# A change to a kernel

A Trainium2 kernel in raw Bass. Each change is traced through the code before it is run; then its result is given, and at the end why.

## The inputs

From the reference program:

~~~python
D_MODEL = 1024
BATCH = 1
SEQ = 256
DEPTH = 2
LRU_WIDTH = 512
LRU_BLOCKS = 8
LRU_BLOCK = LRU_WIDTH // LRU_BLOCKS
LRU_C = 8.0
CONV_WIDTH = 4
RWKV_HEADS = 8
RWKV_HEAD = 64
RWKV_WIDTH = RWKV_HEADS * RWKV_HEAD
W_LORA = 64
A_LORA = 64
G_LORA = 128
LN_X_EPS = 1e-5 * RWKV_HEAD
MLSTM_HEADS = 8
MLSTM_HEAD = 128
MLSTM_WIDTH = MLSTM_HEADS * MLSTM_HEAD
MLSTM_CHUNK = 128
D_FF = 2816
N_EXPERTS = 8
TOP_K = 2
EXPERT_BLOCK = 256
RMS_EPS = 1e-6
EVEN_IN = 2 * LRU_WIDTH + 3 * RWKV_WIDTH + W_LORA + A_LORA + G_LORA
ODD_IN = 2 * MLSTM_WIDTH + 2 * MLSTM_HEADS
kernel_name = 'hybrid_rglru_rwkv7_mlstm_moe'
~~~

The reference program's inputs, by name, type and shape:

~~~text
x: float32 [1, 256, 1024]
l0_norm_mix: float32 [1024]
l0_w_in: float32 [1024, 2816]
l0_conv_w: float32 [4, 512]
l0_conv_b: float32 [512]
l0_gate_a_w: float32 [8, 64, 64]
l0_gate_a_b: float32 [512]
l0_gate_x_w: float32 [8, 64, 64]
l0_gate_x_b: float32 [512]
l0_lru_lambda: float32 [512]
l0_shift_mu: float32 [1792]
l0_w0: float32 [512]
l0_w_up: float32 [64, 512]
l0_a0: float32 [512]
l0_a_up: float32 [64, 512]
l0_g_up: float32 [128, 512]
l0_k_k: float32 [512]
l0_k_a: float32 [512]
l0_r_k: float32 [8, 64]
l0_ln_x_w: float32 [512]
l0_ln_x_b: float32 [512]
l0_w_out: float32 [1024, 1024]
l0_norm_ffn: float32 [1024]
l0_ffn_w1: float32 [1024, 2816]
l0_ffn_w3: float32 [1024, 2816]
l0_ffn_w2: float32 [2816, 1024]
l1_norm_mix: float32 [1024]
l1_w_in: float32 [1024, 2064]
l1_conv_w: float32 [4, 1024]
l1_conv_b: float32 [1024]
l1_wq: float32 [8, 128, 128]
l1_wk: float32 [8, 128, 128]
l1_wv: float32 [8, 128, 128]
l1_ig_b: float32 [8]
l1_fg_b: float32 [8]
l1_mh_norm_w: float32 [1024]
l1_w_out: float32 [1024, 1024]
l1_norm_ffn: float32 [1024]
l1_router: float32 [1024, 8]
l1_moe_w1: float32 [8, 1024, 2816]
l1_moe_w3: float32 [8, 1024, 2816]
l1_moe_w2: float32 [8, 2816, 1024]
final_norm: float32 [1024]
~~~

## The kernel

This version passes the check below. Parts that the changes do not touch are left out, as marked.

~~~python
from contextlib import ExitStack
import numpy as np
import concourse.bass as bass
from concourse import mybir
ALU = mybir.AluOpType
ACT = mybir.ActivationFunctionType
AX = mybir.AxisListType
F32 = mybir.dt.float32
I32 = mybir.dt.int32
U32 = mybir.dt.uint32
U8 = mybir.dt.uint8
P = 128
T = 256
D = 1024
KD = D // P
CH = T // P
F = 2816
NF = F // P
RS = NF // 2
NPAIR = NF // 2
ND = KD // 2
NPROD = 7
STARTS = 7
P1, P6, P5, P7, P4, P2, P3 = range(1, NPROD + 1)
E = 8
HD = 64
L = 64
NC = T // L
LV = 6
DECAY = float(np.exp(-0.5))
SLOTS = 96
PASSES = -(-T // SLOTS)
HALF = F // 2
QN = HALF // 4
NB = QN // 32
STAGES = 2 * E
UNITS = STAGES * KD
PAIRED = E * NB
USLOTS = 10
OVER_SLOTS = 6
DSLOTS = 8
OVER_PAIRS = 6
# ... lines 43 to 48 stand in the diff
for _name, _n in [("l0_norm_mix", 8), ("l0_conv_w", 16), ("l0_conv_b", 4), ("l0_gate_a_b", 4),
                  ("l0_gate_x_b", 4), ("l0_lru_lambda", 4), ("l0_shift_mu", 14), ("l0_w0", 4),
                  ("l0_a0", 4), ("l0_k_k", 4), ("l0_k_a", 4), ("l0_r_k", 4), ("l0_ln_x_w", 4),
                  ("l0_ln_x_b", 4), ("l0_norm_ffn", 8), ("l1_norm_mix", 8), ("l1_conv_w", 32),
                  ("l1_conv_b", 8), ("l1_mh_norm_w", 8), ("l1_norm_ffn", 8), ("moe_norm", 8)]:
    VECS[_name] = NV
    NV += _n
EPS, MEAN_D, ONES, BLK, IDENT, BLKM, SU, FLOOR, IOTA, ROWS = [2 * (i > 0) + P * (i - (i > 0)) for i in range(10)]
MASKS, LOW, EYE = ROWS + P, ROWS + 2 * P, ROWS + 2 * P + (LV - 1) * L
MEANS, PICK = EYE + L, EYE + L + 32
TOK, QUARTER, EVEN, ODD = [PICK + 32 + i for i in (0, 2, 4, 5)]
RANKS, FIRST_KEY, SHORT, CAPS = [PICK + 40 + E * i for i in range(4)]
ROWS_LAST = PICK + 40 + 4 * E
NCONST = ROWS_LAST + P
def constants():
    s, t = np.arange(P)[:, None], np.arange(P)[None, :]
    c = np.zeros((P, NCONST), np.float32)
    c[:, IDENT:IDENT + P] = s == t
    c[:, BLK:BLK + P] = s // HD == t // HD
    c[:, ONES:ONES + P] = 1.0
    c[:, MEAN_D:MEAN_D + P] = 1.0 / D
    c[:, BLKM:BLKM + P] = (s // HD == t // HD) / HD
    c[:, SU:SU + P] = s < t
    c[:, FLOOR:FLOOR + P] = np.where(s <= t, 0.0, 1000.0)
    c[:, IOTA:IOTA + P] = t
    c[:, ROWS:ROWS + P] = np.concatenate([np.arange(32), np.arange(64, 96), np.arange(32, 64), np.arange(32, 64)])
    c[:, ROWS_LAST:ROWS_LAST + P] = np.concatenate([np.arange(32), np.arange(64, 96), np.arange(32), np.arange(64, 96)])
    c[:, RANKS:RANKS + E] = ORDER
    c[:, FIRST_KEY:FIRST_KEY + E] = [100000.0] + list(range(1, E))
    c[:, SHORT:SHORT + E] = [32.0 * (p in SMALL) for p in range(E)]
    c[:, CAPS:CAPS + E] = [SMALL_CAP if p in SMALL else SLOTS for p in range(E)]
    c[:, MEANS + 8] = 1.0 / D
    c[:, PICK:PICK + 32] = s % 32 == np.arange(32)[None, :]
    p = np.arange(P)
    c[:, TOK], c[:, TOK + 1] = p + 1, p + 1 + P
    c[:, QUARTER] = p // 32 - 4
    c[:, EVEN], c[:, ODD] = (p // 32) % 2 == 0, (p // 32) % 2 == 1
    c[:, EPS] = 1e-6
    c[:, EPS + 1] = 1e-5 * HD
    s, t = s % L, np.arange(L)[None, :]
    c[:, MASKS:MASKS + L] = s < t
    c[:, MASKS + L:MASKS + 2 * L] = s <= t
    c[:, EYE:EYE + L] = s == t
    low = np.zeros((P, LV, L), np.float32)
    for lv in range(LV):
        b = 1 << lv
        low[:, lv] = (s // (2 * b) == t // (2 * b)) & ((s // b) % 2 == 1) & ((t // b) % 2 == 0)
    c[:, LOW:LOW + (LV - 1) * L] = low[:, 1:].reshape(P, (LV - 1) * L)
    first = np.concatenate([(s // 2 == t // 2) & (s % 2 == 0) & (t % 2 == 1), low[:, 0] > 0], 1).astype(np.uint8)
    return c, first
def hybrid_rglru_rwkv7_mlstm_moe(nc, A, out):
    ctx = ExitStack()
    with ctx:
        def sb(name, shape, dt=F32):
            return ctx.enter_context(nc.sbuf_tensor(name, shape, dt))
        def sem(name):
            return ctx.enter_context(nc.semaphore(name))
        REG = RS * D
        W = sb("W", [P, 3 * REG + D])
        RA, RB, RC = 0, REG, 2 * REG
        x = sb("x", [P, KD, T])
        xn = sb("xn", [P, KD, T])
        SN = 12900
        SLOT9, PAIR4, PAIR5, PAIR6 = 12640, 8544, 10592, 6496
        S = sb("S", [P, SLOT9 + 8 * QN])
        cf = sb("cf", [P, NCONST])
# ... lines 115 to 118 left out
        ps = ctx.enter_context(nc.psum_tensor("ps", [P, 8, 512], F32))
# ... lines 120 to 297 left out
        dve_seq, act_seq, filled = sem("dve_seq"), sem("act_seq"), sem("filled")
# ... lines 299 to 341 left out
        oh_done, ohg_done, sgt_done, sg_out = [sem(n) for n in ("oh_done", "ohg_done", "sgt_done", "sg_out")]
        m_u, m_silu, m_hid, m_ht, m_d, m_yout, m_sc, m_add, m_gather, m_xg = [sem(n) for n in
            ("m_u", "m_silu", "m_hid", "m_ht", "m_d", "m_yout", "m_sc", "m_add", "m_gather", "m_xg")]
# ... lines 345 to 411 left out
        def _(sp):
# ... lines 413 to 425 left out
                sp.dma_start(f13[p % 3], A["ffn13"][p * P:(p + 1) * P, :].rearrange("p (w k n) -> p w k n", w=2, k=KD)).then_inc(in_f13[p % 3], 16)
            def load2(d):
                sp.dma_start(f2[d], A["ffn2"][d * P:(d + 1) * P, :].rearrange("p (h i n) -> p h i n", h=2, i=NPAIR)).then_inc(in_f2[d], 16)
            sp.wait_ge(y_lru, 1)
            sp.wait_ge(y_done, 4)
            for p in range(3):
                load13(p)
            sp.wait_ge(wo_done, 4)
            load2(0)
            for p in range(3, NPAIR):
                if p == 3:
                    sp.wait_ge(up_done, 2)
                else:
                    sp.wait_ge(prod, prods(p - 3, NPROD))
                load13(p)
            sp.wait_ge(prod, prods(8, NPROD))
            load2(1)
            sp.wait_ge(prod, prods(9, NPROD))
            load2(2)
            w = A["l1_w_in"].rearrange("(k p) n -> p k n", p=P)
            sp.wait_ge(prod, prods(NPAIR, NPROD))
            sp.dma_start(wxm, w[:, :, 0:D]).then_inc(in_xm, 16)
            sp.dma_start(wgt, A["wgt"].rearrange("p (k n) -> p k n", k=KD)).then_inc(in_rt, 16)
            sp.wait_ge(prod, prods(NPAIR + 1, NPROD))
            load2(3)
            sp.wait_ge(prod, prods(NPAIR + 2, NPROD))
            sp.dma_start(wqkv, A["wqkv"].rearrange("p (a h n) -> p a h n", a=3, h=8)).then_inc(in_qkv, 16)
            sp.wait_ge(prod, prods(NPAIR + 3, NPROD))
            sp.dma_start(wz, w[:, :, D:2 * D]).then_inc(in_z, 16)
            sp.dma_start(wrt, A["wrt"].rearrange("p (k e) -> p k e", k=KD)).then_inc(in_wrt, 16)
            sp.wait_ge(row_m, 1)
            sp.dma_start(m_rows, row[:, 2, :]).then_inc(in_m, 16)
            sp.wait_ge(in_m, IM0 + 16)
            for h in range(8):
                sp.dma_start(m_all[:, h, :], m_rows[h:h + 1, :].broadcast_to([P, T])).then_inc(in_m, 16)
            u13 = A["moe13"].rearrange("(u p) n -> u p n", p=P)
            u2 = A["moe2"].rearrange("(u p) n -> u p n", p=P)
            expert = {}
            def read_experts():
                for p in range(1, E):
                    expert[p] = sp.value_load(chosen_expert[0:1, p:p + 1], min_val=1, max_val=E - 1)
            def chosen_rows(src, p, i, n):
                at = sp.snap(expert[p] * n + i, min_val=n, max_val=E * n - 1)
                return src[bass.ds(at, 1)].rearrange("u p n -> (u p) n")
            def load_u(n, u):
                p, i = divmod(u, 2 * KD)
                src = chosen_rows(u13, p, i, 2 * KD) if p else u13[u]
                sp.dma_start(w13[unit_slot(n, u)], src.rearrange("p (w q n) -> p w q n", w=2, q=4)).then_inc(in_u[unit_slot(n, u)], 16)
            def load_d(n, v):
                p, i = divmod(v, NB)
                src = chosen_rows(u2, p, i, NB) if p else u2[v]
                sp.dma_start(w2t[pair_slot(n, v)], src).then_inc(in_d[pair_slot(n, v)], 16)
            def refill_unit(n, u):
                ahead = OVER_SLOTS if n else USLOTS
                if u + ahead < UNITS:
                    sp.wait_ge(m_u, UNITS * n + u + 1)
                    load_u(n, u + ahead)
            def refill_up(n, g):
                for k in range(KD):
                    refill_unit(n, g * KD + k)
            def refill_down(n, pair):
                ahead = OVER_PAIRS if n else DSLOTS
                if pair + ahead < PAIRED:
                    sp.wait_ge(m_d, PAIRED * n + pair + 1)
                    load_d(n, pair + ahead)
            def first_refills():
# ... lines 492 to 498 stand in the diff
                            if NB * e + p + DSLOTS < NB * (E - 1):
                                refill_down(0, NB * e + p)
                for pair in range(NB * (E - 1) - DSLOTS, PAIRED - DSLOTS):
                    refill_down(0, pair)
                sp.wait_ge(m_u, LAST + 1)
                sp.dma_start(wrow, A["wf"].broadcast_to([P, D])).then_inc(in_wf, 16)
            def refills(n):
                refill_up(n, 0)
                for e in range(E):
                    refill_up(n, 2 * e + 1)
                    for p in range(5):
                        refill_down(n, NB * e + p)
                    if e < E - 1:
                        refill_up(n, 2 * e + 2)
                    for p in range(5, NB):
                        refill_down(n, NB * e + p)
            load_u(0, 9)
            load_d(0, 3)
            sp.wait_ge(p1, 4)
            sp.dma_start(wo1, A["l1_w_out"].rearrange("(k p) n -> p k n", p=P)).then_inc(in_wo1, 16)
            sp.wait_ge(p1, 8)
            for i in (4, 5, 6, 7):
                load_u(0, i)
            sp.wait_ge(nd_done, 8)
            for i in range(4):
                load_u(0, i)
            load_d(0, 5)
            sp.wait_ge(wo1_part, WP0 + 1)
            load_u(0, 8)
            sp.wait_ge(wo1_part, WP0 + 2)
            load_d(0, 0)
            sp.wait_ge(y1_done, 8)
            load_d(0, 4)
            sp.wait_ge(wo_done, 8)
            load_d(0, 1)
            load_d(0, 2)
            sp.wait_ge(tk_done, 4)
            sp.wait_ge(mean_done, 4)
            load_d(0, 7)
            sp.wait_ge(flag_done, 1)
            over = sp.value_load(flag[0:1, 0:1], min_val=0, max_val=1)
            read_experts()
            first_refills()
            with sp.If(over != 0):
                sp.wait_ge(in_wf, WF0 + 16)
                for n in range(1, PASSES):
                    read_experts()
                    sp.wait_ge(m_u, UNITS * n)
                    for i in range(OVER_SLOTS):
                        load_u(n, i)
                    sp.wait_ge(m_d, NB * E * n)
                    for v in range(OVER_PAIRS):
                        load_d(n, v)
                    if n == 1:
                        sp.wait_ge(m_add, adds(1, 0))
                        sp.wait_ge(pool_io, 16 * CH)
                        for c in range(CH):
                            sp.dma_start(xback[:, c, :], x_rows[P * c:P * (c + 1), :]).then_inc(in_xr, 16)
                    refills(n)
                sp.wait_ge(m_u, UNITS * PASSES)
                sp.dma_start(wrow, A["wf"].broadcast_to([P, D])).then_inc(in_wf, 16)
            for c, i in ((0, 0), (0, 1), (1, 0), (1, 1)):
                sp.wait_ge(xn_done, 3 * KD + 4 + 2 * c + i + 1)
                sp.dma_start(out[c * P:(c + 1) * P, 512 * i:512 * (i + 1)], xtok[:, c, 512 * i:512 * (i + 1)]).then_inc(stored, 16)
            sp.wait_ge(stored, 16 * 4)
# ... lines 564 to 596 left out
        def _(pe):
# ... lines 598 to 1014 left out
                    channels(2 * i + 3)
                ins = project_out(wo1, range(4, KD), range(2 * i, 2 * i + 2))
                if i in (1, 2):
                    ins.then_inc(wo1_part, 1)
            pe.wait_ge(wrt_done, 1)
            for turn, (square, k) in enumerate([(0, k) for k in range(6)] + [(1, k) for k in range(6)] + [(0, 6), (0, 7), (1, 6), (1, 7)]):
                g = slice(32 * (turn % 4), 32 * (turn % 4) + 32)
                if square:
                    pe.wait_ge(sq_done, 3 * KD + k + 1)
                    ins = mm(ps[g, 0, 0:T], con(MEANS, n=32), sq2[:, k, :], turn < 4, turn >= 12)
                else:
                    pe.wait_ge(res_done, 16 + max(k + 1, 2))
                    ins = mm(ps[g, 0, 0:T], wrt[:, k, :], x[:, k, :], turn < 4, turn >= 12)
            ins.then_inc(mean_done, 1)
            def tokens(i):
                for c in range(CH):
                    for k in range(4):
                        ins = nc.tensor.transpose(ps[:, 4 + 2 * i + c, k * P:(k + 1) * P], x[:, 4 * i + k, c * P:(c + 1) * P], con(IDENT))
                    ins.then_inc(tk_done, 1)
            tokens(0)
            pe.wait_ge(parts_out, 1)
            for c in range(CH):
                ins = mm(ps[:, 1, 16 * c:16 * c + 16], parts[:, c * P:(c + 1) * P], con(PICK, n=16), True, True)
            ins.then_inc(lg_done, 1)
            tokens(1)
            turning(3, 0, 2, True)
            pe.wait_ge(sel_done, 1)
            mm(ps[:, 0, 16:24], con(SU), rt[:, 12, :], True, True)
            mm(ps[:, 0, 24:32], con(ONES), rt[:, 12, :], True, False)
            mm(ps[:, 0, 24:32], con(SU), rt[:, 13, :], False, True).then_inc(pos_done, 1)
            pe.wait_ge(tk_out, 1)
            mm(ps[:, 4, 0:8], con(ONES), rt[:, 12, :], True, False)
            mm(ps[:, 4, 0:8], con(ONES), rt[:, 13, :], False, True).then_inc(count_done, 1)
            def gather_first(j):
                if j == 0:
                    pe.wait_ge(oh_done, 1)
                    pe.wait_ge(tk_out, 4)
                if j >= 2:
                    pe.wait_ge(m_xg, j - 1)
                for k in (2 * j, 2 * j + 1):
                    for c in range(CH):
                        ins = mm(ps[:, 6 + j % 2, (k % 2) * SLOTS:(k % 2 + 1) * SLOTS],
                                 xtok[:, c, k * P:(k + 1) * P], OH[:, c, 0, :], c == 0, c == 1)
                ins.then_inc(m_gather, 1)
            def gather(n, i):
                e0, e1 = GATHERS[i]
                pe.wait_ge(oh_done, 2 * n + (1 if i == 0 else 2))
                if n:
                    pe.wait_ge(xs_done, XS0 + 2 * CH)
                o, w = (e1 - e0) * SLOTS, KD * n * len(GATHERS)
                for k in range(KD):
                    if i == 0:
                        bank, at = k // 2, (k % 2) * o
                    else:
                        bank, at = 6 + k % 2, 0
                        if k >= 2:
                            pe.wait_ge(m_xg, xgs(n) + 4 + 8 * (i - 1) + k - 1)
                        elif i == 2:
                            pe.wait_ge(m_xg, xgs(n) + 12)
                        else:
                            pe.wait_ge(sg_out, sgs(n) + 3 + k)
                    for c in range(CH):
                        rows = xsc[:, c, :].rearrange("p (m k) -> p k m", k=KD)[:, k, :] if i else xsc[:, c, k * P:(k + 1) * P]
                        ins = mm(ps[:, bank, at:at + o], rows,
                                 OH[:, c, e0:e1, :].rearrange("p e s -> p (e s)"), c == 0, c == 1)
                    if i or k % 2:
# ... lines 1081 to 1086 stand in the diff
                ins.then_inc(rr_done, 1)
            def scatter_matrices(n):
                pe.wait_ge(ohg_done, n + 1)
                if n == 0:
                    for c in range(CH):
                        ins = nc.tensor.transpose(ps[:, 7, T + c * P:T + (c + 1) * P], OHg[:, E - 1, c, :], con(IDENT))
                    ins.then_inc(sgt_done, 1)
                    return
                for i in range(4):
                    if i >= 2:
                        pe.wait_ge(sg_out, sgs(n) + i - 1)
                    for u in range(2):
                        for c in range(CH):
                            ins = nc.tensor.transpose(ps[:, 6 + i % 2, u * T + c * P:u * T + (c + 1) * P], OHg[:, 2 * i + u, c, :], con(IDENT))
                    ins.then_inc(sgt_done, 1)
            def scatter(n, e, c):
                if n == 0 and e < E - 1:
                    if c == 0:
                        pe.wait_ge(m_yout, e + 1)
                        pe.wait_ge(sel_made, e + 1)
                    else:
                        pe.wait_ge(m_add, adds(0, e) + 2)
                    t = slice(c * P, (c + 1) * P)
                    for i in range(2):
                        ins = mm(ps[:, 6 + i, :], slot_sel[0][half(i), t], ye[half(i), 0:512], True, e in SMALL, skip_group_check=True)
                        if e in SMALL:
                            ins.then_inc(m_sc, 1)
                    for odd in range(2) if e not in SMALL else ():
                        for i in range(2):
                            ins = mm(ps[:, 6 + i, T * odd:T * odd + T], slot_sel[1 + odd][half(i), t], ye[half(i), 512:768], False, odd == 1, skip_group_check=True)
                            if odd:
                                ins.then_inc(m_sc, 1)
                    return
                if n == 0:
                    if c == 0:
                        pe.wait_ge(m_hid, hids(0, STAGES))
                        pe.wait_ge(m_yout, E)
                    for i in range(2):
                        h = half(i)
                        mm(ps[:, 2 * c + i, :], SG[h, E - 2, c * P:(c + 1) * P], ye[h, 0:512], True, True).then_inc(m_sc, 1)
                    return
                if e == E - 1:
                    pe.wait_ge(m_add, adds(n, e))
                elif c == 0:
                    pe.wait_ge(m_yout, yts(n) + e + 1)
                pe.wait_ge(m_hid, hids(n, min(2 * e + 3, STAGES - 1)) + 1 + c)
                for i in range(2):
                    if e == E - 1 and c == 0:
                        pe.wait_ge(m_yout, yts(n) + e + i + 1)
                        pe.wait_ge(y_half, YH0 + 2 * n + i - 1)
                    ins = mm(ps[:, 2 * c + i, :], SG[:, e, c * P:(c + 1) * P], ye[:, 512 * i:512 * (i + 1)], True, True)
                    if i or e == E - 1:
                        ins.then_inc(m_sc, 1)
            def up(n, g):
                e = g // 2
                if g >= 4 and g % 2 == 0 and n:
                    pe.wait_ge(m_add, adds(n, e - 1))
                if n == 0 and g == 0:
                    pe.wait_ge(count_out, 1)
                if n == 0 and g >= 2 and g % 2 == 0:
                    pe.wait_ge(xg_done, XG0 + e)
                if n and g in (0, 2, 8):
                    pe.wait_ge(m_xg, xgs(n) + {0: 4, 2: 12, 8: 20}[g])
                before = (n, g - 1) if g else (n - 1, STAGES - 1)
                for k in range(KD):
                    u = g * KD + k
                    pe.wait_ge(in_u[unit_slot(n, u)], unit_in(n, u))
                    rows = xg_over[:, e] if n else xg[:, (e + 1) % 2]
                    if n == 0 and g == 0:
                        pe.wait_ge(m_xg, k // 2 + 1)
                    for t in tiles(n, g):
                        if k == 0 and (n or g):
                            pe.wait_ge(m_hid, hids(*before) + (tiles(*before).index(t) + 1 if t in tiles(*before) else 0))
                        for w in range(2):
                            for q in range(4):
                                ins = mm(ps[32 * q:32 * q + 32, 2 * t + w, 0:QN], rows[:, k, 32 * t:32 * t + 32],
                                         w13[unit_slot(n, u)][:, w, q, :], k == 0, k == KD - 1)
# ... lines 1164 to 1169 stand in the diff
                        down(0, e2, p)
            def down(n, e, p):
                if p == 0:
                    pe.wait_ge(m_ht, hids(n, 2 * e + 1))
                    if n or e:
                        pe.wait_ge(m_yout, yts(n) + e)
                    if n == 0 and e:
                        pe.wait_ge(m_add, adds(0, e))
                    if n == 0 and e == 0:
                        pe.wait_ge(ix_done, IX0 + 1)
                        pe.wait_ge(sg_out, 1)
                if p == 5:
                    pe.wait_ge(m_ht, hids(n, 2 * e + 2))
                v = NB * e + p
                pe.wait_ge(in_d[pair_slot(n, v)], pair_in(n, v))
                w2p = w2t[pair_slot(n, v)].rearrange("p (u n) -> p u n", u=2)
                for turn in range(2 if n == 0 and e in SMALL else 3):
                    if turn == 2 and n == 0 and e < E - 1:
                        for u in range(2):
                            h, b = divmod(2 * p + u, NB)
                            for g in range(4):
                                ins = mm(ps[32 * g:32 * g + 32, 7, 0:T], hidT[:, h, 1, 32 * b:32 * b + 32], w2p[:, u, T * g:T * (g + 1)],
                                         p == 0 and u == 0, p == NB - 1 and u == 1, skip_group_check=True)
                        continue
                    for g in range(4):
                        i, odd = divmod(g, 2)
                        u, t = (odd, 1) if turn == 2 else (turn, 2 * odd)
                        h, b = divmod(2 * p + u, NB)
                        ins = mm(ps[32 * g:32 * g + 32, 6 + turn // 2, :], hidT[:, h, t, 32 * b:32 * b + 32],
                                 w2p[:, u, 512 * i:512 * (i + 1)], p == 0 and turn != 1, p == NB - 1 and turn != 0,
# ... lines 1200 to 1207 stand in the diff
                    down(0, E - 1, p)
                for c in range(CH):
                    scatter(0, E - 1, c)
            def experts(n):
                gather(n, 0)
                up(n, 0)
                scatter_matrices(n)
                gather(n, 1)
                up(n, 1)
                gather(n, 2)
                pe.wait_ge(m_xg, xgs(n) + 20)
                for p in range(5):
                    down(n, 0, p)
                for e in range(E):
                    if e < E - 1:
                        up(n, 2 * e + 2)
                    for p in range(5, NB):
                        down(n, e, p)
                    if e < E - 1:
                        up(n, 2 * e + 3)
                        for p in range(5):
                            down(n, e + 1, p)
                            if p in (1, 2):
                                scatter(n, e, p - 1)
                for c in range(CH):
                    scatter(n, E - 1, c)
            turning(3, 0, 1, True)
            gather_first(0)
            gather_first(1)
            up(0, 0)
            pe.wait_ge(flag_done, 1)
            over = pe.value_load(flag[0:1, 0:1], min_val=0, max_val=1)
            first_experts()
            with pe.If(over != 0):
                for n in range(1, PASSES):
                    pe.wait_ge(m_add, adds(n, 0))
                    experts(n)
        @block.scalar
        def _(act):
            n = [0]
            def step(ins):
                n[0] += 1
                ins.then_inc(act_seq, 1)
                act.wait_ge(act_seq, n[0])
            A_ = nc.scalar.activation
            act.dma_start(vec[:, :], A["vecs"]).then_inc(in_con, 16)
            act.dma_start(cf[:, 0:ONES], A["cf"][:, 0:ONES]).then_inc(in_con, 16)
            act.dma_start(lm[:, :], A["lm"]).then_inc(in_late, 16)
            act.dma_start(gb[:, :], A["gb"]).then_inc(in_late, 16)
            def norm_squares(ready, squares=xn):
                for k in range(KD):
                    ready(k)
                    A_(squares[:, k, :], x[:, k, :], ACT.Square).then_inc(sq_done, 1)
            def norm_root(i, bank):
                A_(misc[:, 86:87], con(EPS, n=1), ACT.Sqrt)
                act.wait_ge(mean_done, i + 1)
                if i:
                    act.wait_ge(xn_done, KD * min(i, 3))
                A_(rs[:, :], ps[:, bank, 0:T], ACT.Sqrt, bias=con(EPS, n=1)).then_inc(root_done, 1)
            norm_squares(lambda k: act.wait_ge((in_x, in_x2)[k // 4], 16))
            act.wait_ge(in_con, 32)
            norm_root(0, 4)
            step(A_(SPM, vec[:, VECS["l0_lru_lambda"]:VECS["l0_lru_lambda"] + 4], ACT.Abs))
            A_(SPM, SPM, ACT.Exp, scale=-1.0).then_inc(lam_exp, 1)
            def shifted(i):
                act.wait_ge(proj, i + 1)
# ... lines 1274 to 1441 left out
            def gathered(n, i):
                e0, e1 = GATHERS[i]
                for k in range(KD):
# ... lines 1445 to 1451 left out
                    if i or k % 2:
                        ins.then_inc(m_xg, 1)
            def scatter_matrices(n):
                for i in range(4):
                    act.wait_ge(sgt_done, sgs(n) + i + 1)
                    A_(SG[:, 2 * i:2 * i + 2, :].rearrange("p e t -> p (e t)"), ps[:, 6 + i % 2, :], ACT.Copy).then_inc(sg_out, 1)
# ... lines 1458 to 1481 left out
            def experts(n):
# ... lines 1483 to 1485 left out
                if n:
                    scatter_matrices(n)
# ... lines 1488 to 1527 left out
        def _(dve):
# ... lines 1529 to 1972 left out
            dve.wait_ge(pos_done, 1)
            step(V.tensor_tensor(rt[:, 14:16, :], rt[:, 14:16, :], ps[:, 0, 16:32].rearrange("p (c e) -> p c e", c=CH), ALU.add))
            def gather_matrices(es, scaled):
                for e in es:
                    for c in range(CH):
                        if scaled:
                            ins = V.tensor_scalar(OH[:, c, e, :], con(IOTA, n=SLOTS), rt[:, 14 + c, e:e + 1], rt[:, 6, 4 + c:5 + c], ALU.is_equal, ALU.mult)
                        else:
                            ins = V.tensor_scalar(OH[:, c, e, :], con(IOTA, n=SLOTS), rt[:, 14 + c, e:e + 1], None, ALU.is_equal)
                ins.then_inc(oh_done, 1)
            def row_matrices(es):
                for e in es:
                    for c in range(CH):
                        ins = V.tensor_scalar(OH[:, c, e, :], con(IOTA, n=SLOTS), rt[:, 14 + c, e:e + 1], con(TOK + c, n=1), ALU.is_equal, ALU.mult)
                return ins
            def scatter_rows(es, order):
                for e in es:
                    for c in range(CH):
                        ins = V.tensor_scalar(OHg[:, e, c, :], con(order), rt[:, 14 + c, e:e + 1], rt[:, 8 + c, e:e + 1], ALU.is_equal, ALU.mult)
                ins.then_inc(ohg_done, 1)
            gather_matrices(range(0, 1), True)
            def across(v):
                return v.unsqueeze(1).broadcast_to([P, E, E])
            V.tensor_copy(old4[:, 0:2, :], rt[:, 14:16, :])
            V.tensor_copy(old4[:, 3, :], iota8)
            dve.wait_ge(count_done, 1)
            step(V.tensor_copy(old4[:, 2, :], ps[:, 4, 0:8]), count_out)
            step(V.scalar_tensor_tensor(key, old4[:, 2, :], float(E), con(FIRST_KEY, n=E), ALU.mult, ALU.add))
            step(V.tensor_tensor(less, across(key), key.unsqueeze(2).broadcast_to([P, E, E]), ALU.is_lt))
            step(V.reduce_sum(rank, less, AX.X))
            step(V.tensor_tensor(perm, across(rank), con(RANKS, n=E).unsqueeze(2).broadcast_to([P, E, E]), ALU.is_equal))
            V.tensor_tensor(less, perm.rearrange("p a e -> p e a"), across(iota8), ALU.mult)
            for a in range(4):
                ins = V.tensor_tensor(moved[:, a], perm, across(old4[:, a, :]), ALU.mult)
            step(ins)
            V.reduce_sum(place, less, AX.X)
            step(V.reduce_sum(new4, moved, AX.X))
            V.tensor_copy(chosen_expert[0:1, :], new4[0:1, 3, :])
            step(V.tensor_tensor(new4[:, 2, :], new4[:, 2, :], con(CAPS, n=E), ALU.subtract))
            step(V.reduce_max(rt[:, 6, 2:3], new4[:, 2, :], AX.X))
            step(V.tensor_scalar(rt[:, 6, 3:4], rt[:, 6, 2:3], 0.0, None, ALU.is_gt))
            V.tensor_copy(flag[0:1, 0:1], rt[0:1, 6, 3:4]).then_inc(flag_done, 1)
            step(V.tensor_scalar(old4[:, 0:2, :], new4[:, 0:2, :], 31.5, None, ALU.is_gt))
            step(V.tensor_tensor(old4[:, 0:2, :], old4[:, 0:2, :], con(SHORT, n=E).unsqueeze(1).broadcast_to([P, CH, E]), ALU.mult))
            step(V.tensor_tensor(rt[:, 14:16, :], new4[:, 0:2, :], old4[:, 0:2, :], ALU.add))
            for c in range(CH):
                for k in range(2):
                    ins = V.tensor_scalar(chosen[:, c, k, :], iota8, rt[:, 4 + c, k:k + 1], None, ALU.is_equal)
            step(ins)
            step(V.tensor_tensor(chosen, chosen, place.unsqueeze(1).unsqueeze(1).broadcast_to([P, CH, 2, E]), ALU.mult))
            step(V.reduce_sum(rt[:, 4:6, 0:2], chosen, AX.X))
            step(V.tensor_tensor(rt[:, 6, 0:2], rt[:, 2:4, 1], rt[:, 2:4, 0], ALU.subtract))
            step(V.tensor_tensor(rt[:, 6, 0:2], rt[:, 6, 0:2], rt[:, 6, 4:6], ALU.mult), rt_exp_in)
            dve.wait_ge(rt_exp, 1)
            step(V.tensor_scalar(rt[:, 7, 0:2], rt[:, 6, 0:2], 1.0, None, ALU.add))
            step(V.reciprocal(rt[:, 7, 0:2], rt[:, 7, 0:2]))
            step(V.tensor_tensor(rt[:, 7, 2:4], rt[:, 7, 0:2], rt[:, 6, 0:2], ALU.mult))
            for c in range(CH):
                V.tensor_scalar(rt[:, 8 + c, :], iota8, rt[:, 4 + c, 0:1], rt[:, 7, c:c + 1], ALU.is_equal, ALU.mult)
                ins = V.tensor_scalar(rt[:, 10 + c, :], iota8, rt[:, 4 + c, 1:2], rt[:, 7, 2 + c:3 + c], ALU.is_equal, ALU.mult)
            step(ins)
            step(V.tensor_tensor(rt[:, 8:10, :], rt[:, 8:10, :], rt[:, 10:12, :], ALU.add))
            scatter_rows(range(E - 1, E), ROWS_LAST)
            row_matrices(range(1, E))
            dve.wait_ge(m_gather, 4)
            row_matrices(range(0, 1)).then_inc(oh_done, 1)
            def slots():
                dve.wait_ge(rr_done, RR0 + 1)
                V.tensor_tensor(rowsel[:, 0:16, :], ps[:, 6, :].rearrange("p (b s) -> p b s", s=32),
                                con(PICK, n=32).unsqueeze(1).broadcast_to([P, 16, 32]), ALU.mult)
                step(V.tensor_tensor(rowsel[:, 16:24, :], ps[:, 7, 0:T].rearrange("p (b s) -> p b s", s=32),
                                     con(PICK, n=32).unsqueeze(1).broadcast_to([P, 8, 32]), ALU.mult))
                step(V.reduce_sum(vrow, rowsel, AX.X))
                vr = vrow.rearrange("p (e b) -> p e b", b=3)
                step(V.tensor_scalar(v6, vr[:, :, 0], con(EVEN, n=1), None, ALU.mult))
                for c in range(CH):
                    for odd in range(2):
                        ins = V.tensor_scalar(token_of[1 + odd][:, c, :], vr[:, :, 1], con((EVEN, ODD)[odd], n=1), None, ALU.mult)
                step(ins)
                step(V.scalar_tensor_tensor(v6, vr[:, :, 2], con(ODD, n=1), v6, ALU.mult, ALU.add))
                for c in range(CH):
                    V.tensor_scalar(token_of[0][:, c, :], v6, -1.0 - P * c, None, ALU.add)
                    for odd in range(2):
                        V.tensor_scalar(token_of[1 + odd][:, c, :], token_of[1 + odd][:, c, :], -1.0 - P * c, None, ALU.add)
                step(V.tensor_scalar(tok4, vrow, 0.0, 8.0 * T, ALU.is_equal, ALU.mult))
                step(V.tensor_scalar(vrow, vrow, 4.0, con(QUARTER, n=1), ALU.mult, ALU.add))
                V.tensor_tensor(gidx[:, :], tok4, vrow, ALU.add)
                dve.wait_ge(sgt_done, 1)
                dve.wait_ge(pool_io, 16 * CH)
                V.tensor_copy(SG[:, E - 2, :], ps[:, 7, T:2 * T]).then_inc(sg_out, 1)
                V.memset(landed, 0.0).then_inc(ix_done, 1)
            def slots_of(e):
                for a in range(1 if e in SMALL else 3):
                    for c in range(CH):
                        ins = V.tensor_scalar(slot_sel[a][:, c * P:(c + 1) * P], con(IOTA), token_of[a][:, c, e:e + 1], None, ALU.is_equal)
                ins.then_inc(sel_made, 1)
            def scattered(e, c):
                for i in range(2):
                    o = slice(512 * i, 512 * (i + 1))
                    dve.wait_ge(m_sc, adds(0, e) + 2 * c + i + 1)
                    V.scalar_tensor_tensor(xtok[:, c, o], ps[:, 6 + i, :], rt[:, 8 + c, e:e + 1], xtok[:, c, o], ALU.mult, ALU.add).then_inc(m_add, 1)
            def gathered(e):
                dve.wait_ge(g_in, gins(e))
                for b in tiles(0, 2 * e):
                    ins = V.transpose(turned[:, T * b:T * (b + 1)], landed[:, T * b:T * (b + 1)])
                step(ins)
                V.memset(landed, 0.0)
                w0 = VECS["moe_norm"]
                for b in tiles(0, 2 * e):
                    ins = V.tensor_tensor(xg[:, (e + 1) % 2, :, 32 * b:32 * b + 32], turned[:, T * b:T * (b + 1)].rearrange("p (k s) -> p k s", k=KD),
                                          vec[:, w0:w0 + KD].unsqueeze(2).broadcast_to([P, KD, 32]), ALU.mult)
                ins.then_inc(xg_done, 1)
            def add(n, e, c):
                dve.wait_ge(m_sc, adds(n, e) + c + 1)
                V.tensor_tensor(xtok[:, c, :], xtok[:, c, :], ps[:, 2 * c:2 * c + 2, :].rearrange("p b n -> p (b n)"), ALU.add).then_inc(m_add, 1)
            def add_half(first, c, i, done):
                dve.wait_ge(m_sc, first + 2 * c + i + 1)
                return V.tensor_tensor(xtok[:, c, 512 * i:512 * (i + 1)], xtok[:, c, 512 * i:512 * (i + 1)], ps[:, 2 * c + i, :], ALU.add).then_inc(done, 1)
            def last_out(n):
                dve.wait_ge(m_d, NB * E * (n + 1))
                for i in range(2):
                    V.tensor_copy(ye[64:128, 512 * i:512 * (i + 1)], ps[64 * i:64 * i + 64, 7, :]).then_inc(y_half, 1)
            def hidden(n, g):
                e, h = divmod(g, 2)
                for j, t in enumerate(tiles(n, g)):
                    i = hids(n, g) + j
                    dve.wait_ge(m_silu, i + 1)
                    if i:
                        dve.wait_ge(m_ht, i)
                    V.tensor_tensor(hid, sil[:, i % 2, :], ps[:, 2 * t + 1, 0:QN], ALU.mult).then_inc(m_hid, 1)
                    dve.wait_ge(m_hid, i + 1)
                    if t == 0:
                        if g == 0:
                            dve.wait_ge(sgt_done, sgs(n + 1))
                        if g >= 2:
# ... lines 2108 to 2116 stand in the diff
                if n == 0:
                    gathered(2)
                for e in range(E):
                    if e < E - 1:
                        if n == 0:
                            slots_of(e)
                        hidden(n, 2 * e + 2)
                        for c in range(CH) if n == 0 else ():
                            scattered(e, c)
                        hidden(n, 2 * e + 3)
                        if n == 0 and e + 3 < E:
                            gathered(e + 3)
                        if n:
                            for c in range(CH):
                                add(n, e, c)
                if n:
                    last_out(n)
            def added(n):
                for c, i in ((0, 0), (0, 1), (1, 0), (1, 1)):
                    add_half(adds(n, E - 1), c, i, m_add)
                dve.wait_ge(m_add, adds(n + 1, 0))
            dve.wait_ge(flag_done, 1)
            over = dve.value_load(flag[0:1, 0:1], min_val=0, max_val=1)
            experts(0)
            with dve.If(over != 0):
                dve.wait_ge(xs_done, XS0 + CH)
                for turn in range(1, PASSES):
                    added(turn - 1)
                    V.tensor_scalar(rt[:, 14:16, :], rt[:, 14:16, :], -float(SLOTS), None, ALU.add).then_inc(pos_shifted, 1)
                    dve.wait_ge(pos_shifted, PS0 + turn)
                    gather_matrices(range(0, 1), False)
                    gather_matrices(range(1, E), False)
                    scatter_rows(range(E), ROWS)
                    experts(turn)
                dve.wait_ge(m_sc, adds(PASSES, 0))
                dve.wait_ge(in_wf, WF0 + 32)
            def scaled(c, i):
                o = slice(512 * i, 512 * (i + 1))
                V.scalar_tensor_tensor(xtok[:, c, o], xtok[:, c, o], frec[:, c:c + 1], wrow[:, o], ALU.mult, ALU.mult).then_inc(xn_done, 1)
            def total(c):
                dve.wait_ge(sq_done, 4 * KD + 2 * c + 2)
                V.tensor_tensor(ftot[:, c:c + 1], fsum[:, 2 * c:2 * c + 1], fsum[:, 2 * c + 1:2 * c + 2], ALU.add).then_inc(sum_done, 1)
            def inverse(c):
                dve.wait_ge(root_done, 5 + c)
                step(V.reciprocal(frec[:, c:c + 1], frec[:, c:c + 1]))
            for c, i in ((0, 0), (0, 1), (1, 0)):
                add_half(adds(0, E - 1), c, i, xn_done)
            total(0)
            add_half(adds(0, E - 1), 1, 1, xn_done)
            dve.wait_ge(in_wf, WF0 + 16)
            inverse(0)
            scaled(0, 0)
            total(1)
            scaled(0, 1)
            inverse(1)
            scaled(1, 0)
            scaled(1, 1)
def inputs_of(i):
    def a(name):
        return np.asarray(i[name])
    o = {}
    o["xT"] = np.ascontiguousarray(a("x")[0].T)
    vecs = np.zeros((P, NV), np.float32)
    for name, at in VECS.items():
        if name == "moe_norm":
            v = a("l1_norm_ffn").reshape(P, KD)
# ... lines 2183 to 2229 left out
~~~

## The check

Each version is built for the chip and then run in the instruction-level simulator with its race detector on. The run must end, and the outputs must be finite and agree with the reference within bounds. A version can fail by a data race, a semaphore race, a deadlock, NaN or inf, wrong values, a read of memory that it has not written, or a refusal by the build. The simulator fills memory that was never written with NaN and refuses most reads of bytes that still belong to an earlier tile. The race detector takes semaphore waits and drains, with what follows from them, as order. Queue order serves between TensorE's matmuls and transposes, except in the row-tile case below; on another engine it does not order a compute instruction's write after an earlier compute instruction's read, whatever the distance. It also counts as data races, when nothing orders them, two engines on one PSUM bank and 32-partition quadrant, reads included; two matmuls from different row tiles of one tiling mode into one bank and quadrant; and two Pool instructions in which different Q7 cores both read or both write the same 16 partitions, the cores being counted from each operand's start partition. A wait on an engine's compute instruction covers its earlier compute instructions. Most reads of SBUF or PSUM bytes last written under another tensor's name are refused, padding included.

## Change 1, to the kernel above

~~~diff
--- before.py
+++ after.py
@@ -43,6 +43,7 @@
 GATHERS = ((0, 1), (1, 4), (4, 8))
 SMALL = (1, 4, 7)
 SMALL_CAP = 64
+ROWS_AT, PAIR6_AT = 4, 6
 ORDER = [7] + [SMALL.index(p) if p in SMALL else len(SMALL) + [q for q in range(1, E) if q not in SMALL].index(p) for p in range(1, E)]
 VECS = {}
 NV = 0
@@ -492,7 +493,7 @@
                 for g in range(STAGES):
                     for k in range(KD):
                         refill_unit(0, g * KD + k)
-                        if g * KD + k == KD + 2:
+                        if g * KD + k == PAIR6_AT:
                             sp.wait_ge(ix_done, IX0 + 1)
                             load_d(0, 6)
                         for e, p in pairs_behind(g, k):
@@ -1081,6 +1082,7 @@
                         ins.then_inc(m_gather, 1)
             def slot_rows():
                 pe.wait_ge(oh_done, 2)
+                pe.wait_ge(m_xg, 4)
                 for bank, b0, b1 in ((6, 0, 512), (7, 512, E * SLOTS)):
                     for c in range(CH):
                         ins = mm(ps[:, bank, 0:b1 - b0], con(ONES), OH[:, c, :, :].rearrange("p e s -> p (e s)")[:, b0:b1], c == 0, c == 1)
@@ -1164,6 +1166,9 @@
                     ins.then_inc(m_u, 1)
                     if n == 0 and g == 0 and k < 2:
                         gather_first(k + 2)
+                    if n == 0 and g == 0 and k == ROWS_AT:
+                        slot_rows()
+                        scatter_matrices(0)
                     if n == 0 and g % 2 and g >= 3 and k < CH:
                         scatter(0, (g - 3) // 2, k)
                     for e2, p in pairs_behind(g, k) if n == 0 else ():
@@ -1200,8 +1205,6 @@
                                  skip_group_check=True)
                 ins.then_inc(m_d, 1)
             def first_experts():
-                slot_rows()
-                scatter_matrices(0)
                 for g in range(1, STAGES):
                     up(0, g)
                 for p in range(NB):
@@ -2108,9 +2111,9 @@
                             dve.wait_ge(m_d, NB * (E * n + e - 1) + (NB if h else 6))
                     V.transpose(hidT[:, h, t, :], hid).then_inc(m_ht, 1)
             def experts(n):
-                hidden(n, 0)
                 if n == 0:
                     slots()
+                hidden(n, 0)
                 if n == 0:
                     gathered(1)
                 hidden(n, 1)
~~~

### Trace

1. Hunks in order.
 - Constants: `ROWS_AT, PAIR6_AT = 4, 6`.
 - SP `first_refills`: `load_d(0, 6)` behind `ix_done` moves from unit 10 to unit 6.
 - PE `slot_rows`: gains `pe.wait_ge(m_xg, 4)`; writes PSUM banks 6 and 7.
 - PE `up`: calls `slot_rows()` and `scatter_matrices(0)` after k == 4 of g == 0.
 - PE `first_experts`: loses both calls.
 - DVE `experts(0)`: `slots()` now precedes `hidden(n, 0)`.

2. Can PE stall at k = 4 for ever? `slot_rows` needs `oh_done` 2. The first increment comes from `gather_matrices(range(0, 1), True)`, the second from `row_matrices(range(0, 1))` after `dve.wait_ge(m_gather, 4)`. `gather_first(0)` and `(1)` run before `up(0, 0)`, and `gather_first(2)` and `(3)` at k = 0 and 1, so `m_gather` is 4 before k = 4. DVE's remaining routing waits, `pos_done`, `count_done` and `rt_exp`, do not depend on k = 4; PE issued its two of them earlier. The new `m_xg` 4 counts the scalar engine's evacuations of those four gathers, whose body is partly left out, and k = 3's `pe.wait_ge(m_xg, k // 2 + 1)` already asks for 2, k = 6's for 4. No cycle appears.

3. Do the new bank 6 and 7 writes run over gathers still being read? `gather_first(j)` writes bank `6 + j % 2`, so j = 2 and 3 are the last users. `m_xg` 4 puts both reads behind. The open accumulation in `up` sits at `2 * t + w`; with at most three tiles that is banks 0 to 5, so flags in 6 and 7 do not disturb it.

4. SP at unit 6: `refill_unit(0, 6)` waits `m_u` 7, then `ix_done`. That comes at the end of `slots()`, which needs `rr_done`, `sgt_done` 1 and `pool_io`. PE gives the first two after k = 4, before units 5 to 7, and units 0 to 9 were loaded ahead by `load_u(0, ...)`. Refills of unit 17 onward wait, while PE can finish `up(0, 0)`. The Pool side of `pool_io` is left out. No cycle is printed.

5. DVE order. Formerly `hidden(0, 0)` came first, and for its t == 0, g == 0 it holds `dve.wait_ge(sgt_done, sgs(n + 1))`. `scatter_matrices(0)` increments `sgt_done` once on its last transpose, and `slots()` itself uses `dve.wait_ge(sgt_done, 1)` for that same transpose. So DVE formerly entered `slots()` with the transposes complete. Does anything now replace that wait before the reads in `slots()`?

6. PE, in order: the bank 6 matmuls, then the bank 7 matmuls into `ps[:, 7, 0:256]` (E * SLOTS = 768, less 512), ending with `ins.then_inc(rr_done, 1)`. Then `pe.wait_ge(ohg_done, n + 1)`, i.e. 1, and two transposes into `ps[:, 7, T + c * P:T + (c + 1) * P]`, columns 256 to 511 of bank 7, all four quadrants.

7. DVE in `slots()`: `dve.wait_ge(rr_done, RR0 + 1)`, a read of `ps[:, 6, :]`, then a read of `ps[:, 7, 0:T]`, all 128 partitions. The `sgt_done` wait stands many instructions later, just before `V.tensor_copy(SG[:, E - 2, :], ps[:, 7, T:2 * T])`.

8. Does `ohg_done` hold PE back? It is raised by `scatter_rows(range(E - 1, E), ROWS_LAST)`, issued before the `row_matrices` whose end raises `oh_done` 2. It is therefore met already when `slot_rows` starts, and PE waits on nothing DVE does after `rr_done`.

9. So the transposes and the bank 7 read both follow `rr_done` with no semaphore between them. The columns are disjoint, but the Trainium skill's PSUM page says TensorE writing and VectorE reading one bank and quadrant collide whatever the address. The check counts exactly that as a race. No left-out line lies between these instructions: `slot_rows`, `scatter_matrices` and `slots` are printed in full.

10. Remaining places. `hidden(0, 0)` still waits on `sgt_done`, now redundantly. `down(0, 0, 0)` still waits `ix_done` and `sg_out`. Whether `rowsel`, `vrow` or `landed` share bytes with `hid` or `sil` depends on lines left out.

11. Ranking: the bank 7 conflict is unordered on every schedule and is met in the first pass, before any output. No deadlock was found ahead of it. The forecast is a data race, a PSUM bank conflict between the `OHg` transposes and the `rowsel` read, caused by moving `slots()` ahead of the `sgt_done` wait in `hidden(0, 0)`.

Verdict before the run: it fails with a data race (chance of passing: 5 in 100).

### Result

The version failed with a data race.

~~~text
PsumBankConflict: PSUM bank conflict (core 0): DVE READ(ps) and the earlier PE WRITE(ps) both use PSUM bank 7, partitions 0-31, and nothing orders them: the earlier instruction is PE instruction #2324 and engine DVE is only synchronized with PE instructions through #2322.
Prior Instruction I-7852 :  PE Matmult out=[dt.float32@ps_set+3968:[[4096, 128], [1, 128]]] in=[dt.float32@cf_set+386:[[1898, 128], [1, 128]], dt.float32@S_set+4512:[[15456, 128], [1, 128]]] start_tensor_calc=True stop_tensor_calc=True is_transpose=True tile_size=(128, 128) tile_position=(0, 0)  update:S[sgt_done]++1
Current Instruction I-23540 : DVE TensorTensor out=[dt.float32@S_set+7264:[[15456, 128], [1, 256]]] in=[dt.float32@ps_set+3584:[[4096, 128], [1, 256]], dt.float32@cf_set+1698:[[1898, 128], [0, 8], [1, 32]]] op=AluOpType.mult  update:S[dve_seq]++1
~~~

## Trying a fix

Steps 5 to 9 found it. PE #2324 is the second transpose, `ps_set+3968` being bank 7 column 384. DVE holds only `rr_done`, through #2322, when it reads `ps_set+3584`. The `sgt_done` wait must precede this read; the bank 6 read needs only `rr_done`.

~~~diff
--- before.py
+++ after.py
@@ -2044,4 +2044,5 @@
                 V.tensor_tensor(rowsel[:, 0:16, :], ps[:, 6, :].rearrange("p (b s) -> p b s", s=32),
                                 con(PICK, n=32).unsqueeze(1).broadcast_to([P, 16, 32]), ALU.mult)
+                dve.wait_ge(sgt_done, 1)
                 step(V.tensor_tensor(rowsel[:, 16:24, :], ps[:, 7, 0:T].rearrange("p (b s) -> p b s", s=32),
                                      con(PICK, n=32).unsqueeze(1).broadcast_to([P, 8, 32]), ALU.mult))
@@ -2061,5 +2062,4 @@
                 step(V.tensor_scalar(vrow, vrow, 4.0, con(QUARTER, n=1), ALU.mult, ALU.add))
                 V.tensor_tensor(gidx[:, :], tok4, vrow, ALU.add)
-                dve.wait_ge(sgt_done, 1)
                 dve.wait_ge(pool_io, 16 * CH)
                 V.tensor_copy(SG[:, E - 2, :], ps[:, 7, T:2 * T]).then_inc(sg_out, 1)
~~~

`sgt_done` reaches 1 with the second transpose, so both are complete before DVE touches bank 7, and the later `SG` copy stays covered. PE needs nothing from `slots()` to issue them, so no cycle arises. The remaining risk is a hidden overlap: `slots()` now writes `SG` and `landed` before `m_silu` has shown `up(0, 0)` finished, and their addresses are left out. That weighs moderately. Chance of passing: 82 in 100.

The patched version passed the check.

The run confirms that `sgt_done` 1 before the bank 7 read was the missing order, and no deadlock or overlap showed behind it; the patched version was not run on a chip. The patch cures the fault and gives up no part of the change: the bank 6 read may still overlap the transposes. Calling `scatter_matrices(0)` ahead of `slot_rows()`, with the `m_xg` wait moved before it, should order them too.

## Why change 1 failed

The rule that decides is the check's: two engines may not use one PSUM bank and quadrant without order, whatever the columns. Before the change, `hidden(0, 0)` ran first on DVE, and its `dve.wait_ge(sgt_done, sgs(n + 1))` protected the read.

On a chip the two could overlap in time: the Trainium skill's PSUM page states that this raises `PSUM_COLLISION` and gives wrong read data, disjoint columns included.

The trace in hindsight. The forecast was right. Steps 5 to 9 decided it and hold. Step 2 rested partly on the scalar engine's left-out body, step 4 on the left-out Pool side of `pool_io`, and step 10 left the placement of `rowsel` open. The patched version passed with one wait moved ahead of the bank 7 read, so in the simulator no deadlock, early refill or overlap remained behind the conflict.

To carry over. When a block is moved ahead of another on one engine, list the waits it used to inherit from that block, and test each PSUM access against other engines' accesses, reads against reads included, by bank and quadrant, not by column.
